# A change to a kernel

A Trainium2 kernel in Tile. Each change is traced through the code before it is run; then its result is given, and at the end why.

## The inputs

From the reference program:

~~~python
D_MODEL = 1024
BATCH = 1
SEQ = 256
DEPTH = 2
N_HEADS = 16
HEAD_DIM = D_MODEL // N_HEADS
D_FF = 4 * D_MODEL
N_A_LAYERS = DEPTH // 2
N_B_LAYERS = DEPTH - N_A_LAYERS
MOBA_BLOCK = 256
MOBA_TOPK = 3
MOBA_Q_CHUNK = 16
FOX_Q_BLOCK = 128
RMS_EPS = 1e-6
NEG_INF = -1e30
DEPTH_2 = 1
EXPAND = 2
D_MIX = EXPAND * D_MODEL
D_SSD = D_MIX // 2
D_MLA = D_MIX - D_SSD
SSD_HEAD_DIM = 64
SSD_HEADS = D_SSD // SSD_HEAD_DIM
SSD_GROUPS = 2
SSD_HPG = SSD_HEADS // SSD_GROUPS
SSD_STATE = 128
CONV_WIDTH = 4
CHUNK = 128
MLA_HEADS = 8
QK_NOPE = 64
QK_ROPE = 32
QK_DIM = QK_NOPE + QK_ROPE
V_HEAD = D_MLA // MLA_HEADS
Q_LORA = 384
KV_LORA = 256
ROPE_THETA = 10000.0
Q_BLOCK = 128
D_FF_2 = 2816
N_MOD = 9
EPS = 1e-6
D_CONV = D_SSD + 2 * SSD_GROUPS * SSD_STATE
IN_WIDTHS = (D_SSD, D_SSD, SSD_GROUPS * SSD_STATE, SSD_GROUPS * SSD_STATE,
             SSD_HEADS, Q_LORA, KV_LORA, QK_ROPE)
D_IN_PROJ = sum(IN_WIDTHS)
IN_SPLITS = tuple(int(v) for v in np.cumsum(IN_WIDTHS)[:-1])
def setup_inputs(seed=0):
    out = dict(first_inputs(seed))
    for name, value in second_inputs(seed + 1).items():
        if name != "x":
            out[name + "_2"] = value
    return out
def setup_inputs(seed=0):
    import zlib
    import numpy as np
    out = dict(_drawn_inputs(seed))
    spreads = {}
    factors = {'attn_norm': 8.0,
     'kv_norm': 8.0,
     'mlp_norm': 3.275,
     'final_norm': 2.708,
     'conv_b_2': 7.442,
     'd_skip_2': 7.442,
     'ssd_norm_w_2': 3.302,
     'q_norm_w_2': 8.0,
     'kv_norm_w_2': 3.142,
     'mla_norm_w_2': 3.257,
     'norm_ffn2_2': 3.438}
    for name, (base, spread) in spreads.items():
        noise = np.random.default_rng([zlib.crc32(name.encode()), seed]).standard_normal(out[name].shape)
        drawn = base * np.exp(spread * noise) if base else spread * noise
        out[name] = __import__('jax').numpy.asarray(drawn.astype(out[name].dtype))
    for name, factor in factors.items():
        out[name] = (out[name] * factor).astype(out[name].dtype)
    return out
~~~

## The kernel

This version passes the check below. Parts that the changes do not touch are left out, as marked.

~~~python
import math
from contextlib import ExitStack
import concourse.bass as bass
import concourse.tile as tile
from concourse import mybir
from concourse._compat import with_exitstack
from concourse.bass_isa import ReduceOp
F32 = mybir.dt.float32
F32R = mybir.dt.float32r
I32 = mybir.dt.int32
AF = mybir.ActivationFunctionType
OP = mybir.AluOpType
AX = mybir.AxisListType
S = 256
# ... lines 15 to 18 left out
TP = 128
# ... lines 20 to 23 left out
def kernel_body(ctx: ExitStack, tc: tile.TileContext, a: dict, out: bass.AP):
    nc = tc.nc
    PE, ACT, DVE, POOL = nc.tensor, nc.scalar, nc.vector, nc.gpsimd
# ... lines 27 to 38 left out
    cbp = pool("cbp", 3)
    dram = pool("dram", 1, space=bass.MemoryType.DRAM)
    psa = pool("psa", 4, space=bass.MemoryType.PSUM)
    psm = pool("psm", 4, space=bass.MemoryType.PSUM)
    ctx.enter_context(tc.manual_schedule())
    def acc_ps(shape=(TP, 512)):
# ... lines 45 to 51 stand in the diff
        return b4.tile(list(shape), dt, tag="b", name=name)
    def tt(shape, name="t", dt=F32):
        return tiny.tile(list(shape), dt, tag="t", name=name)
    def f(ap):
        return ap.bitcast(F32)
    def tok(t):
        return slice(t * TP, (t + 1) * TP)
    def cols(s):
        return slice(s * 512, (s + 1) * 512)
    sides = []
    def start(gen):
        s = [gen, 1]
        sides.append(s)
        return s
# ... lines 66 to 70 left out
    def tick():
        for s in list(sides):
            s[1] -= 1
            if s[1] <= 0:
                advance(s)
    def finish(*some):
        while any(s in sides for s in some):
            for s in some:
                if s in sides:
                    advance(s)
    def after_all(*some):
        while any(s in sides for s in some):
# ... lines 83 to 85 left out
    at = {"dma": 0, "prep": 0, "live": 0}
# ... lines 87 to 90 left out
    def slab(w, r0, nk, c0, n, gain=None, m=None, early=0):
        m = m or max(1, 1024 // n)
        got = []
# ... lines 94 to 102 left out
    def load_ahead(most=RB):
        while at["dma"] < min(len(plan), at["prep"] + most):
# ... lines 105 to 109 left out
            else:
                w, r, m, c0, n = e[:5]
# ... lines 112 to 121 left out
    def prepare():
# ... lines 123 to 125 left out
        if e[0] is None:
# ... lines 127 to 129 left out
        if e[6]:
            ready[i] = []
            for k in range(m):
                hi, lo = pair("q", (TP, n))
                ACT.copy(hi, raw[:, k])
                POOL.tensor_tensor(lo, raw[:, k], f(hi), op=OP.subtract)
                ready[i].append((hi, lo))
            return
        hi = whp.tile([TP, m, n], F32R, tag="wh", name="wh")
        lo = whp.tile([TP, m, n], F32R, tag="wl", name="wl")
        if gain is None:
            ACT.copy(hi, raw)
            (POOL if i in on_pool else DVE).tensor_tensor(lo, raw, f(hi), op=OP.subtract)
        else:
            for k in range(m):
                ACT.mul(hi[:, k], raw[:, k], gain[k])
                DVE.scalar_tensor_tensor(out=lo[:, k], in0=raw[:, k], scalar=gain[k], in1=f(hi[:, k]),
                                         op0=OP.mult, op1=OP.subtract)
        ready[i] = [(hi[:, k], lo[:, k]) for k in range(m)]
        at["live"] += 1
    def take(i):
        load_ahead()
        more = 0 if hold else 2 if i else 1
        while at["prep"] < len(plan):
            e = plan[at["prep"]]
            if at["prep"] > i:
                early = e[0] is not None and e[6]
                if not more or not (early or at["live"] < WB):
                    break
                more -= e[0] is not None and not early
            prepare()
            load_ahead()
        return ready[i]
    def done(i):
        ready.pop(i)
# ... lines 165 to 171 stand in the diff
            PE.matmul(p, lhsT=xh, rhs=wl, start=False, stop=False)
            PE.matmul(p, lhsT=xl, rhs=wh, start=False, stop=last and n == len(ws) - 1)
    def by_token(idx, xs, ps, first=True, last=True, token_first=False, after=None, before=None):
        at_k = [sum(plan[i][2] for i in idx[:n]) for n in range(len(idx))]
        order = [(n, t) for t in range(2) for n in range(len(idx))] if token_first else \
            [(n, t) for n in range(len(idx)) for t in range(2)]
        for n, t in order:
            if before is not None:
                before(t, at_k[n])
            ws = take(idx[n])
            part(ps[t], xs(t)[at_k[n]:at_k[n] + len(ws)], ws, first and n == 0,
                 last(t, n) if callable(last) else last and n == len(idx) - 1)
            if t == 1:
                done(idx[n])
            if after is not None and n == len(idx) - 1:
                after(t)
            tick()
    def by_feature(idx, xT, ps, before=None):
        k = 0
        for i in idx:
# ... lines 192 to 198 stand in the diff
                    PE.matmul(o, lhsT=wh[:, c], rhs=xh, start=k == 0 and n % 2 == 0, stop=False)
                    PE.matmul(o, lhsT=wh[:, c], rhs=xl, start=False, stop=False)
                    PE.matmul(o, lhsT=wl[:, c], rhs=xh, start=False, stop=k == 7 and n % 2 == 1)
                k += 1
                if k % 2:
# ... lines 204 to 209 stand in the diff
        ACT.copy(hi, src)
        DVE.tensor_tensor(lo, src, f(hi), op=OP.subtract)
    def transposed_into(hi, lo, blocks):
        p = mm_ps((TP, len(blocks), TP))
        for j, b in enumerate(blocks):
            PE.transpose(p[:, j, :], b, ident)
        split(hi, lo, p)
    def blocks(x, n=4):
        return [x[:, k * TP:(k + 1) * TP] for k in range(n)]
    def transposed(bl, tag):
        hi, lo = pair(tag, (TP, len(bl), TP))
# ... lines 221 to 232 stand in the diff
        return [(hi[:, j, :], lo[:, j, :]) for j in range(2)]
    def by_block(hT):
        return lambda t: [(x[:, tok(t)], y[:, tok(t)]) for x, y in hT]
    def square_sum(ss, i, x, n):
        junk = sb("ra", name="junk")
        ACT.activation(out=junk[:, 0:x.shape[1]], in_=x, func=AF.Square, scale=n ** -0.5, accum_out=ss[:, i:i + 1])
    def mean_square(parts, n, eps=EPS):
        ss = tt((TP, 2), "ss")
        for i, x in enumerate(parts):
            square_sum(ss, i, x, n)
        return total(ss, len(parts), eps)
    def total(ss, n, eps):
        v = tt((TP, 1), "v")
        if n == 2:
            POOL.tensor_scalar(v, ss[:, 0:1], ss[:, 1:2], eps, op0=OP.add, op1=OP.add)
        else:
            POOL.tensor_scalar(v, ss[:, 0:1], eps, None, op0=OP.add)
        return v
    def rsqrt(v):
        y = tt((TP, 1), "y")
        POOL.tensor_tensor(y, v, minus_half, op=OP.pow)
# ... lines 254 to 261 left out
    def log1p_of(e, shape):
        z = tt(shape, "z")
        q = tt(shape, "q")
        DVE.tensor_scalar(q, e, 2.0, None, op0=OP.add)
        DVE.reciprocal(q, q)
        DVE.tensor_tensor(z, e, q, op=OP.mult)
        DVE.tensor_tensor(q, z, z, op=OP.mult)
        r = tt(shape, "r")
        DVE.tensor_scalar(r, q, 1.0 / 17, None, op0=OP.mult)
        for c in (15, 13, 11, 9, 7, 5, 3):
            DVE.scalar_tensor_tensor(out=r, in0=r, scalar=1.0 / c, in1=q, op0=OP.add, op1=OP.mult)
        DVE.scalar_tensor_tensor(out=r, in0=r, scalar=1.0, in1=z, op0=OP.add, op1=OP.mult)
        DVE.tensor_scalar(r, r, 2.0, None, op0=OP.mult)
# ... lines 275 to 277 left out
    POOL.affine_select(out=ident, in_=ident, pattern=[[-1, TP]], compare_op=OP.not_equal,
                       fill=1.0, base=0, channel_multiplier=1)
    minus_half = const.tile([TP, 1], F32)
    POOL.memset(minus_half, -0.5)
    h = [res.tile([TP, D], F32, name=f"h{t}") for t in range(2)]
    def columns(n, parts, queue):
        rows = sb("ra", (TP, TP), name="rows")
        r = 0
        for src in parts:
# ... lines 287 to 290 left out
        p = mm_ps((TP, n))
        PE.transpose(p, rows[0:n, :], ident[0:n, 0:n])
# ... lines 293 to 296 left out
    def keep_warm(n):
        p = mm_ps((TP, TP))
        for _ in range(n):
            PE.transpose(p, ident, ident)
    keep_warm(10)
    cols0 = columns(16, [a["attn_norm"].rearrange("l (k p) -> (l k) p", p=TP)], nc.scalar)
    nc.sync.dma_start(h[0][:, cols(0)], a["x"][0, tok(0), cols(0)])
    g_attn = [col_list(cols0, 0, 8), col_list(cols0, 8, 8)]
    cols1 = const.tile([TP, 24], F32)
    cols2 = const.tile([TP, 89], F32)
    g_mlp = [col_list(cols1, 0, 8), col_list(cols1, 8, 8)]
    g_kv = col_list(cols1, 16, 8)
    def plan_attention(qkv, w_o):
        ids = {}
        for g in range(2):
            for n in ((2, 0, 1) if g == 0 else (0, 1, 2)):
                w, c0, gain = qkv[n]
                ids["qkv"[n], g] = slab(w, 0, 8, c0 + g * 512, 512, gain)
        for g in range(2):
            for s in range(2):
                ids["o", g, s] = slab(w_o, g * 512, 4, s * 512, 512)
# ... lines 318 to 336 stand in the diff
    M0 = plan_hidden([(a["w_up"][0], g_mlp[0])], a["w_down"][0], MLP_CUTS, 0.5, after=1)
    A1 = plan_attention([(a["fox_w_q"][0], 0, g_attn[1]), (a["w_kv"], 0, g_kv), (a["w_kv"], D, g_kv)], a["w_o"][1])
    M1 = plan_hidden([(a["w_up"][1], g_mlp[1])], a["w_down"][1], MLP_CUTS, 0.45)
    F1 = plan_hidden([(a["ffn1_w_gate_2"][0], None), (a["ffn1_w_up_2"][0], None)], a["ffn1_w_down_2"][0], FFN_CUTS,
                     0.55, 3)
    X = {"dt": slab(w_in, 0, 8, 2560, 400, early=3), "ckv": slab(w_in, 0, 8, 2960, 288, m=2),
         "bc": slab(w_in, 0, 8, D + 1024, 512)}
    for hf in range(2):
        X["uq", hf] = slab(a["w_uq_2"][0], 0, 3, hf * 384, 384, col_list(cols2, 60, 3))
        for q in range(2):
            X["ukv", hf, q] = slab(a["w_ukv_2"][0], 0, 2, hf * 768 + q * 384, 384, col_list(cols2, 63, 2))
# ... lines 348 to 351 left out
    for n, (r0, c) in enumerate(((D, 73), (D + 512, 77), (0, 65), (512, 69))):
        for s in range(2):
            X["out", n, s] = slab(w_out, r0, 4, s * 512, 512, col_list(cols2, c, 4))
    F2 = plan_hidden([(a["ffn2_w_gate_2"][0], None), (a["ffn2_w_up_2"][0], None)], a["ffn2_w_down_2"][0], FFN_CUTS,
                     0.3, 3)
    load_ahead(1)
    nc.sync.dma_start(h[1][:, cols(0)], a["x"][0, tok(1), cols(0)])
    load_ahead(2)
    for t in range(2):
        nc.sync.dma_start(h[t][:, cols(1)], a["x"][0, tok(t), cols(1)])
    load_ahead()
    ones = const.tile([TP, TP], F32)
    POOL.memset(ones, 1.0)
    upper = const.tile([TP, TP], F32)
    POOL.affine_select(out=upper, in_=ones, pattern=[[1, TP]], compare_op=OP.is_ge,
                       fill=0.0, base=0, channel_multiplier=-1)
    after = const.tile([TP, TP], F32)
    POOL.affine_select(out=after, in_=ones, pattern=[[-1, TP]], compare_op=OP.is_gt,
                       fill=0.0, base=0, channel_multiplier=1)
    dist = const.tile([TP, S], F32)
    POOL.iota(dist, pattern=[[-1, S]], base=TP, channel_multiplier=1, allow_small_or_imprecise_dtypes=True)
    POOL.affine_select(out=dist, in_=dist, pattern=[[-1, S]], compare_op=OP.is_ge, fill=1e32,
                       base=TP, channel_multiplier=1)
    mask = const.tile([TP, S], F32)
    POOL.memset(mask, 0.0)
    POOL.affine_select(out=mask, in_=mask, pattern=[[-1, S]], compare_op=OP.is_ge, fill=NEG,
                       base=TP, channel_multiplier=1)
    ada = {}
    def ada_begin(n):
        acc = adap.tile([TP, 512], F32, tag="ada", name="ada")
# ... lines 382 to 385 left out
    def ada_step(raw, j, half, kk):
# ... lines 387 to 391 left out
        acc = ada["acc"]
# ... lines 393 to 410 left out
                g = row_bc(norm2[j // 3][cols(s)], 512, sb("rb", name="gn"), nc.sync)
# ... lines 412 to 419 left out
    def attention(halves_, scores, biased, values, put, ready_v=lambda: True, pace=None, give=None):
        sc, pT = {}, {}
        spacing, waits = pace[0], pace[1:]
        def half(s):
# ... lines 424 to 426 left out
            pr = sb("pr", (TP, nh, (t + 1) * TP))
# ... lines 428 to 445 left out
            o = sb("pT", (TP, nh * (t + 1), TP))
# ... lines 447 to 457 left out
        def weigh(i, o_T, rs):
            t, nh = halves_[i][:2]
            vs = values(i)
# ... lines 461 to 465 left out
        parts, s, due = [], 0, 0
# ... lines 467 to 484 left out
    HALVES = [(0, 4, 0, 0), (0, 4, 0, 1), (1, 2, 0, 0), (1, 2, 0, 1), (1, 2, 4, 0), (1, 2, 4, 1)]
    def heads_attention(g, q, k, v, bias, mixT):
# ... lines 487 to 489 left out
        def scores(i):
            t, nh, h0, half = HALVES[i]
            got = [mm_ps((TP, nh, (t + 1) * TP)) for _ in range(2)]
            for j in range(nh):
                blk, b = divmod(h0 // 2 + j, 2)
                for e in range(2):
                    r = slice(64 * e, 64 * e + 64)
                    PE.matmul(got[e][:, j, :], lhsT=q[blk][r, b, tok(t)], rhs=k[blk][r, b, 0:(t + 1) * TP],
                              start=True, stop=bias is None)
                if bias is not None:
                    for e in range(2):
                        PE.matmul(got[e][:, j, :], lhsT=bias["of"][g][64 * e:64 * e + 48, h0 + e + 2 * j, :],
                                  rhs=bias["key"][64 * e:64 * e + 48, 0:(t + 1) * TP], start=False, stop=True)
            return {i: got[0], i + 1: got[1]}
        def biased(i, pr, sc):
            t, nh = HALVES[i][:2]
            if bias is None:
                d = dist if t == 1 else dist[:, TP:S]
                for j in range(nh):
                    slope = 2.0 ** (-8.0 * (8 * g + head(i, j) + 1) / H)
                    DVE.scalar_tensor_tensor(out=pr[:, j, :], in0=d, scalar=-8.0 * slope, in1=sc[:, j, :],
                                             op0=OP.mult, op1=OP.add)
                return 0.125
            mk = mask[:, TP:S] if t == 0 else mask
            for j in range(nh):
                hd = 8 * g + head(i, j)
                DVE.scalar_tensor_tensor(out=pr[:, j, :], in0=sc[:, j, :], scalar=bias["query"][:, t, hd:hd + 1], in1=mk,
                                         op0=OP.add, op1=OP.add)
            return 0.125
        def give(i, pT):
            t, nh, h0, _ = HALVES[i]
            o = mm_ps((TP, nh, TP))
            for j in range(nh):
                for kb in range(t + 1):
                    for e in range(2):
                        c = (h0 + 2 * j + e) * 64
                        PE.matmul(o[64 * e:64 * e + 64, j, :], lhsT=v[kb][:, c:c + 64],
                                  rhs=pT[e][:, j * (t + 1) + kb, :], start=kb == 0, stop=kb == t)
            if mix[t] is None:
                mix[t] = pair("m", (TP, 4, TP))
            hi, lo = (x[:, h0 // 2:h0 // 2 + nh, :] for x in mix[t])
            split(hi, lo, o)
            if h0 // 2 + nh == 4:
                mixT[t] += [tuple(x[:, k, :] for x in mix[t]) for k in range(4)]
        def run():
# ... lines 535 to 541 stand in the diff
        rt = []
        def roots(ps, v):
            finish(*squares)
            for t in range(2):
                rstd.append(rsqrt(vs[t][0]))
            yield 2
            ys = []
            for t in range(2):
                y = sb("ra", (TP, TP), name="rstdb")
                DVE.tensor_copy(y, rstd[t].to_broadcast([TP, TP]))
                ys.append(y)
            yield 4
            p = mm_ps((TP, S))
            for t in range(2):
                PE.transpose(p[:, tok(t)], ys[t], ident)
            r = sb("rr", (TP, S), name="rrow")
            ACT.copy(r, p)
            rrow.append(r)
# ... lines 560 to 562 left out
        def values(g, v):
            ps = [acc_ps() for _ in range(2)]
            def before0(t, k):
                if g == 0:
                    before(t, k)
                    if t == 1 and k == 4:
                        rt.append(start(roots(ps, v)))
                        if layer == 1:
                            start_bias()
            by_token(ids["v", g], lambda t: by_t(xT, t), ps, before=before0,
                     after=lambda t: g and evacuate(t, ps, v))
        def evacuate(t, ps, v):
            o = sb("q", name="vtok")
            ACT.mul(o, ps[t], rstd[t])
            v.append(o)
        def queries(n, g, before=()):
            ps = [acc_ps((TP, 2, S)) for _ in range(2)]
            by_feature(ids[n, g], xT, ps)
            finish(*before)
            got = []
            for p in ps:
                o = sb("q", (TP, 2, S), name=n + "T")
                DVE.tensor_tensor(o, p, rrow[0].unsqueeze(1).to_broadcast([TP, 2, S]), op=OP.mult)
                got.append(o)
            return got
# ... lines 588 to 590 left out
        if layer == 1:
            bias = {"of": head_of}
        def start_bias():
            fb.append(start(forget_bias(xT, rstd, bias)))
        values(0, v[0])
        q = queries("q", 0, rt)
        k = queries("k", 0)
        finish(*fb)
        chain0 = start(heads_attention(0, q, k, v[0], bias, mixT[0]))
        q, k = queries("q", 1), queries("k", 1)
# ... lines 601 to 606 stand in the diff
        def last_mix(t):
            while len(mixT[1][t]) < 4:
                advance(chain1)
            return mixT[1][t]
        def update(t, s):
            DVE.tensor_tensor(h[t][:, cols(s)], acc[t][s], h[t][:, cols(s)], op=OP.add)
            next_chain(t, s)
        token_first([ids["o", 1, s] for s in range(2)], last_mix, acc, False, update, BY_HALF)
    def token_first(ids, xs, acc, first, update, order=None, tail=None):
        for t, s in order or ((0, 0), (0, 1), (1, 0), (1, 1)):
            if tail is not None and (t, s) == (1, 1):
                tail(ids[s], xs(t))
                return
            n = 0
            for i in ids[s]:
                ws = take(i)
                part(acc[t][s], xs(t)[n:n + len(ws)], ws, first and n == 0, i == ids[s][-1])
                n += len(ws)
                if t == 1:
                    done(i)
                if i == ids[s][-1]:
                    update(t, s)
                    if (t, s) == (0, 1) and not order:
                        hold.append(True)
                tick()
    def raw_chain(xT, ss, vs, first):
        chains = [[None, None], [None, None]]
        def chain(t, s):
            if s == 0:
                ss[t] = tt((TP, 2), "ss")
            if first:
# ... lines 638 to 643 left out
            if first:
                squares.append(start(square(t, s)))
            elif s == 1:
                vs[t].append(total(ss[t], 2, EPS))
        def square(t, s):
            yield 2
            square_sum(ss[t], s, h[t][:, cols(s)], D)
            if s == 1:
                vs[t].append(total(ss[t], 2, EPS))
        def go(t, s):
            chains[t][s] = start(chain(t, s))
        return chains, go
    def residual_chain(first=False):
        xT, vs = [], [[], []]
        chains, go = raw_chain(xT, [None, None], vs, first)
# ... lines 659 to 700 stand in the diff
            DVE.scalar_tensor_tensor(out=h[t][:, cols(s)], in0=p, scalar=r2[t], in1=h[t][:, cols(s)],
                                     op0=OP.mult, op1=OP.add)
            next_chain(t, s)
        hidden(plans, MLP_CUTS, up, update, order)
    def forget_bias(xT, rstd, bias):
# ... lines 706 to 712 stand in the diff
        fT = sb("ra", (H, S), name="fT")
        ACT.copy(fT, p)
        yield 3
        p = mm_ps((TP, 2, H))
        y = tt((TP, 2, H), "fy")
        for t in range(2):
            PE.transpose(p[:, t, :], fT[:, tok(t)], ident[0:H, 0:H])
        for t in range(2):
            DVE.scalar_tensor_tensor(out=y[:, t, :], in0=p[:, t, :], scalar=rstd[t], in1=bf_bc,
                                     op0=OP.mult, op1=OP.add)
        e = tt((TP, 2, H), "fe")
        DVE.scalar_tensor_tensor(out=e, in0=y, scalar=-1.0, in1=y, op0=OP.mult, op1=OP.min)
# ... lines 725 to 728 left out
        DVE.scalar_tensor_tensor(out=lf, in0=y, scalar=0.0, in1=l1, op0=OP.min, op1=OP.subtract)
        lf8 = sb("ra", (TP, 2, TP), name="lf8")
        POOL.memset(lf8, 0.0)
# ... lines 732 to 734 left out
        p = mm_ps((TP, 2, H))
        pT = mm_ps((TP, S))
        for t in range(2):
            PE.matmul(p[:, t, :], lhsT=upper, rhs=lf[:, t, :], start=True, stop=t == 0)
            PE.matmul(pT[:, tok(t)], lhsT=lf8[:, t, :], rhs=upper, start=True, stop=t == 0)
            if t == 1:
                PE.matmul(p[:, t, :], lhsT=ones, rhs=lf[:, 0, :], start=False, stop=True)
                PE.matmul(pT[:, tok(t)], lhsT=lf8[:, 0, :], rhs=ones, start=False, stop=True)
        bias["query"] = c = const.tile([TP, 2, H], F32, name="c")
        ACT.mul(c, p, 8.0)
        bias["key"] = k = const.tile([TP, S], F32R, name="ck")
        ACT.copy(k, pT)
        for i in (32, 96):
            DVE.tensor_tensor(k[i:i + 32], pT[i:i + 32], f(k[i:i + 32]), op=OP.subtract)
    const_tiles = {n: const.tile([TP, H], F32, name=n) for n in ("bf_bc", "dtb_bc", "a_bc", "ds_bc")}
    bf_bc, dtb_bc, a_bc, ds_bc = const_tiles.values()
    c_act = const.tile([TP, 8], F32)
    b_ada = const.tile([TP, 256], F32)
# ... lines 753 to 766 stand in the diff
    head_of = []
    def heads_of():
        e = tt((TP, H), "e")
        POOL.tensor_tensor(e, ident[:, 0:H], ident[:, 32:32 + H], op=OP.add)
        for i in (64, 96):
            POOL.tensor_tensor(e, e, ident[:, i:i + H], op=OP.add)
        for g in range(2):
            x = big((TP, 8, TP), "of", F32R)
            POOL.tensor_copy(x, e[:, 8 * g:8 * g + 8].unsqueeze(2).to_broadcast([TP, 8, TP]))
            head_of.append(x)
    def setup():
        yield 8
        yield from fill_columns(cols1, [a["mlp_norm"].rearrange("l (k p) -> (l k) p", p=TP),
                                        a["kv_norm"].rearrange("(k p) -> k p", p=TP)])
        raw = sb("rb", (TP, 8, H), name="wf")
        nc.gpsimd.dma_start(raw, a["w_f"].rearrange("(k p) f -> p k f", p=TP))
        for n, t in (("b_f", bf_bc), ("dt_bias_2", dtb_bc), ("a_log_2", a_bc), ("d_skip_2", ds_bc)):
            row_bc(a[n] if n == "b_f" else a[n][0], H, t)
# ... lines 785 to 790 stand in the diff
        pos_i = tt((TP, 2), "pos_i", I32)
        nc.gpsimd.dma_start(pos_i, a["positions_2"].rearrange("o (t p) -> p (o t)", p=TP))
# ... lines 793 to 799 stand in the diff
        freq = tt((TP, 16), "freq")
        for i in range(16):
            POOL.memset(freq[:, i:i + 1], INV_FREQ[i])
        ang = tt((TP, 2, 16), "ang")
        turns = tt((TP, 2, 16), "turns")
        DVE.tensor_tensor(ang, pos.unsqueeze(2).to_broadcast([TP, 2, 16]),
                          freq.unsqueeze(1).to_broadcast([TP, 2, 16]), op=OP.mult)
        DVE.tensor_scalar(turns, ang, 1.0 / (2 * math.pi), 12582912.0, op0=OP.mult, op1=OP.add)
        DVE.tensor_scalar(turns, turns, 12582912.0, None, op0=OP.subtract)
        p1, p2 = 6.28125, 2029.0 / 2 ** 20
        for c in (p1, p2, 2 * math.pi - p1 - p2):
            DVE.scalar_tensor_tensor(out=ang, in0=turns, scalar=-c, in1=ang, op0=OP.mult, op1=OP.add)
        DVE.tensor_scalar(ang, ang, 3.1415925, -3.1415925, op0=OP.min, op1=OP.max)
        yield 1
        ACT.activation(out=c_act, in_=cols2[:, 81:89], func=AF.Silu)
        ACT.activation(out=sin, in_=ang, func=AF.Sin)
        DVE.scalar_tensor_tensor(out=ang, in0=ang, scalar=-1.0, in1=ang, op0=OP.mult, op1=OP.max)
        DVE.tensor_scalar(ang, ang, -1.0, math.pi / 2, op0=OP.mult, op1=OP.add)
        ACT.activation(out=cos, in_=ang, func=AF.Sin)
        ACT.activation(out=a_bc, in_=a_bc, func=AF.Exp)
    def modulated(xT, t, src, ys, r, shift):
        for s in range(2):
            DVE.scalar_tensor_tensor(out=ys[s], in0=src[s], scalar=r, in1=shift[:, cols(s)], op0=OP.mult, op1=OP.add)
# ... lines 823 to 826 left out
    def add_gated(acc, t, c, gate):
        y = sb("ra", (TP, c.stop - c.start), name="gated")
        DVE.tensor_tensor(y, acc, gate[:, c], op=OP.mult)
        DVE.tensor_tensor(h[t][:, c], h[t][:, c], y, op=OP.add)
    def norm_chain(shift, gain):
        xT, ss, ys, chains = [], [None, None], [[], []], [None, None]
        def part(t, s):
# ... lines 834 to 836 left out
            y = sb("rb", name="hn")
            DVE.tensor_tensor(y, h[t][:, cols(s)], gain[:, cols(s)], op=OP.mult)
            ys[t].append(y)
# ... lines 840 to 844 left out
        def go(t, s):
            chains[t] = start(part(t, s))
        return xT, chains, go
    def two_norms_chain(fin, shift, gain):
        xT, ss, su, u, chains = [], [None, None], [None, None], [[], []], [None, None]
        def part(t, s):
            if s == 0:
                ss[t], su[t] = tt((TP, 2), "ss"), tt((TP, 2), "su")
            y = sb("rb", name="u")
# ... lines 854 to 858 left out
            if s == 1:
# ... lines 860 to 862 left out
                rr, r = rsqrt(w), rsqrt(v)
                yield 1
                yield from modulated(xT, t, halves(h[t]), [sb("rb", name="hn") for _ in range(2)], rr, shift)
# ... lines 866 to 870 left out
        def go(t, s):
            chains[t] = start(part(t, s))
        return xT, chains, go
    def ready_tokens(chains):
        def before(t, k):
            finish(chains[t])
            if t == 1:
                hold.clear()
        return before
    def ffn(plans, xT, chains, gate, next_chain, between, tail=None):
        pending = []
        def first_up(ids):
            parts = [pair("m", (TP, 2, S)) for _ in range(2)]
            sg = []
            def gates(t):
                x = sb("ra", name="sg")
                ACT.activation(out=x, in_=ps[t], func=AF.Silu)
                sg.append(x)
            def chain(t, q):
                yield 4
                for i, (hi, lo) in enumerate(parts):
                    transposed_into(hi[:, :, tok(t)], lo[:, :, tok(t)], blocks(q)[2 * i:2 * i + 2])
            def products(t):
                q = sb("rb", name="gu")
                DVE.tensor_tensor(q, sg[t], ps[t], op=OP.mult)
                pending.append(start(chain(t, q)))
            ps = [mm_ps() for _ in range(2)]
            by_token(ids[0], lambda t: by_t(xT, t), ps, token_first=True,
                     before=ready_tokens(chains), after=gates)
            ps = [mm_ps() for _ in range(2)]
            by_token(ids[1], lambda t: by_t(xT, t), ps, token_first=True, after=products)
            return [(hi[:, j, :], lo[:, j, :]) for hi, lo in parts for j in range(2)]
        def up(j, ids):
# ... lines 904 to 928 stand in the diff
        hidden(plans, FFN_CUTS, up, update, None, tail)
    def rope(dst, src, t, n):
        c, s = (x[:, t, :].unsqueeze(1).to_broadcast([TP, n, 16]) for x in (cos, sin))
        u1, u2 = src[:, :, 0:16], src[:, :, 16:32]
        m = [trp.tile([TP, n, 16], F32, tag="tr", name="tr") for _ in range(4)]
        for o, u, w in ((m[0], u1, c), (m[1], u2, s), (m[2], u2, c), (m[3], u1, s)):
            DVE.tensor_tensor(o, u, w, op=OP.mult)
        DVE.tensor_tensor(dst[:, :, 0:16], m[0], m[1], op=OP.subtract)
        DVE.tensor_tensor(dst[:, :, 16:32], m[2], m[3], op=OP.add)
    def head_T(x, name):
        p = mm_ps((TP, 4, TP))
        for i in range(4):
            PE.transpose(p[0:96, i, :], x[:, i, :], ident)
        o = sb("q", (TP, 4, TP), name=name)
        ACT.copy(o[0:96], p[0:96])
        return o
    def mixer(xT, chains, gate, next_chain, between):
        kern = [col_list(cols2, w * 12, 12) for w in range(4)]
        kbias = col_list(cols2, 48, 12)
# ... lines 948 to 955 left out
        def steps():
# ... lines 957 to 961 left out
            DVE.scalar_tensor_tensor(out=dt, in0=dtr, scalar=0.0, in1=l1, op0=OP.max, op1=OP.add)
# ... lines 963 to 965 left out
            p = mm_ps((TP, 2, H))
            PE.matmul(p[:, 0, :], lhsT=after, rhs=dA[:, 0, :], start=True, stop=True)
# ... lines 968 to 978 left out
            x = sb("rb", (TP, 384), name="cq")
# ... lines 980 to 984 left out
            x = sb("rb", (TP, 288), name="ckv")
# ... lines 986 to 1005 left out
                th = sb("ra", (TP, 2, S), name="th")
# ... lines 1007 to 1014 left out
            xf = [sb("rb", (TP, 2, S), name="xf") for _ in range(2)]
# ... lines 1016 to 1027 left out
        ps = [acc_ps((TP, 2, S)) for _ in range(2)]
# ... lines 1029 to 1044 left out
                x = sb("rb", (TP, 4, 96), name="qtok")
# ... lines 1046 to 1048 left out
            ktok = [sb("rb", (TP, 4, 96), name="ktok") for _ in range(2)]
# ... lines 1050 to 1105 left out
        ps = [acc_ps((TP, 2, S)) for _ in range(2)]
# ... lines 1107 to 1109 left out
        ps = [acc_ps((TP, 2, S)) for _ in range(2)]
        by_feature(X["xs", 1], xT, ps)
        def ssd(g):
# ... lines 1113 to 1117 left out
            xd = sb("rb", name="xdd")
# ... lines 1119 to 1130 left out
            for s in range(len(units) + 2):
# ... lines 1132 to 1134 left out
                    m = sb("gm", (TP, 4, TP))
# ... lines 1136 to 1138 left out
                if s >= 2:
# ... lines 1140 to 1142 left out
                    for i in range(4):
                        c0 = (4 * b + i) * 64
# ... lines 1145 to 1158 left out
                    prev = sb("rb", name="prev")
# ... lines 1160 to 1163 left out
                    yo = sb("ra", (TP, 8, 64), name="yo")
# ... lines 1165 to 1201 left out
                th = sb("ra", name="th")
                ACT.activation(out=th, in_=psz[t], func=AF.Tanh, scale=0.5)
                y = sb("pT", name="sz")
# ... lines 1205 to 1210 left out
        acc = [[acc_ps() for _ in range(2)] for _ in range(2)]
        finish(*norms)
        for n in range(3):
            if n == 1:
                between()
# ... lines 1216 to 1218 left out
            for s in range(2):
                by_token(X["out", n, s], lambda t: src[t][4 * (n % 2):4 * (n % 2) + 4], [acc[t][s] for t in range(2)],
                         first=n == 0, last=False)
        def update(t, s):
            add_gated(acc[t][s], t, cols(s), gate)
            next_chain(t, s)
        def last_part(t):
            while len(yT[t]) < 8:
                advance(ssd1)
            return yT[t][4:8]
        token_first([X["out", 3, s] for s in range(2)], last_part, acc, False, update)
    for x, picks in ((A0["o", 0, 1], (0, 1)), (A0["o", 1, 1], (0, 1)), (A1["o", 0, 1], (0, 1)),
                     (A1["o", 1, 1], (0, 1)), (F1[0][0][0], (3,)), (X["bc"], (0, 1, 2)), (X["xs", 0], (0,)),
                     (X["xs", 1], (2, 3)), (X["z", 0], (0, 1, 2, 3)), (X["z", 1], (0, 1, 3)), (X["ckv"], (0,)),
                     (A0["o", 0, 0], (0, 1)), (A0["o", 1, 0], (0,)), (A1["o", 0, 0], (1,)), (A1["o", 1, 0], (1,)),
                     (F1[0][1][0], (0, 1)), (F2[0][0][0], (1,)), (F2[0][1][0], (1,)), (M0[1][-1][0], (1,)),
                     (F1[1][-1][0], (0,)), (F1[1][-1][1], (0, 1)), (F1[0][0][1], (0,)), (F2[0][0][1], (0, 3))):
        on_pool.update(x[n] for n in picks)
    keep = const
    squares = []
    xT, vs, chains, go = residual_chain(True)
    for t in range(2):
        for s in range(2):
            go(t, s)
    finish(chains[0][0])
    keep_warm(6)
    hold.append(True)
    take(A0["v", 0][0])
    hold.clear()
# ... lines 1248 to 1258 stand in the diff
    cur, nxt = nxt, residual_chain()
    attention_layer(1, A1, cur[0], cur[1], cur[2], nxt[3])
    cur = nxt
    mods, late = {}, {}
    def ahead1(j):
        if j in (3, 4, 5):
            mods[j - 3] = modulation(j - 3)
        elif j == 6:
            warm(AF.Silu)
# ... lines 1268 to 1276 left out
    def ahead3():
        mods.update((i, modulation(i)) for i in range(6, 8))
        late["ffn2"] = norm_chain(mods[6], mods[7])
    mixer(late["mix"][0], late["mix"][1], mods[5], lambda t, s: late["ffn2"][2](t, s), ahead3)
    def ahead4(j):
        if j == 4:
            mods[8] = modulation(8)
        elif j == 2:
            late["fin"] = row_bc(a["norm_final_2"], D, big(name="fin"))
    ss, z = [tt((TP, 3), "ss") for _ in range(2)], {}
    def last(t, n):
        yield 1
        v = total(ss[t], 2, EPS)
        if n == 3:
            DVE.tensor_tensor(v, v, ss[t][:, 2:3], op=OP.add)
        r = rsqrt(v)
        yield 2
        DVE.tensor_scalar(z[t, 1], z[t, 1], r, None, op0=OP.mult)
        nc.sync.dma_start(out[0, tok(t), cols(1)], z[t, 1])
# ... lines 1296 to 1298 left out
    def go_last(t, s, c=None):
# ... lines 1300 to 1302 left out
            z[t, s] = sb("rb", name="z")
        c0, n = c if c else (0, 512)
# ... lines 1305 to 1309 left out
    def tail(ids, xs):
        slabs = [take(i) for i in ids]
        for c0 in (0, 256):
# ... lines 1313 to 1330 left out
_OUTS = [((1, 256, 1024), 'float32')]
def kernel(**inputs):
# ... lines 1333 to 1344 left out
    for i, (shape, dtype) in enumerate(_OUTS):
        dt = _mybir.dt.from_np(_np.dtype(dtype))
        outs.append(nc.dram_tensor(f"out_{i}_dram", shape, dt, kind="ExternalOutput").ap())
# ... lines 1348 to 1350 left out
    got = tuple(r.results[0][f"out_{i}_dram"] for i in range(len(_OUTS)))
    return got[0]
~~~

## The check

Each version is built for the chip and then run in the instruction-level simulator with its race detector on. The run must end, and the outputs must be finite and agree with the reference within bounds. A version can fail by a data race, a semaphore race, a deadlock, NaN or inf, wrong values, a read of memory that it has not written, or a refusal by the build. The simulator fills memory that was never written with NaN and refuses most reads of bytes that still belong to an earlier tile. Tile gives a tile its slot at its first write; tiles of one tag take their slots in the order in which the code first writes them, while other ready work may be reordered; a deadlock over slots is found when the kernel is built.

## Change 1, to the kernel above

~~~diff
--- before.py
+++ after.py
@@ -45,7 +45,7 @@
         return psa.tile(list(shape), F32, tag="acc", name="acc")
     def mm_ps(shape=(TP, 512)):
         return psm.tile(list(shape), F32, tag="mm", name="mm")
-    BUFS = {"x": 4, "q": 12, "m": 10, "ra": 3, "rb": 6, "pr": 3, "pT": 4, "gm": 3, "rr": 1}
+    BUFS = {"x": 2, "q": 12, "m": 10, "ra": 3, "rb": 6, "pr": 3, "pT": 4, "gm": 3, "rr": 1}
     def sb(tag, shape=(TP, 512), dt=F32, name=None):
         return s2.tile(list(shape), dt, tag=tag, name=name or tag, bufs=BUFS[tag])
     def big(shape=(TP, D), name="b", dt=F32):
@@ -165,7 +165,7 @@
         if not plan[i][6]:
             at["live"] -= 1
     def by_t(xT, t):
-        return [(x[0][:, j, tok(t)], x[1][:, j, tok(t)]) for x in xT for j in range(4)]
+        return [(x[:, j, 0, tok(t)], x[:, j, 1, tok(t)]) for x in xT for j in range(4)]
     def part(p, xs, ws, first, last):
         for n, ((xh, xl), (wh, wl)) in enumerate(zip(xs, ws)):
             PE.matmul(p, lhsT=xh, rhs=wh, start=first and n == 0, stop=False)
@@ -192,7 +192,7 @@
             if before is not None:
                 before(k)
             for wh, wl in take(i):
-                xh, xl = (z[:, k % 4, :] for z in xT[k // 4])
+                xh, xl = (xT[k // 4][:, k % 4, e, :] for e in range(2))
                 for n in range(2 * len(ps)):
                     c = slice(n * TP, (n + 1) * TP)
                     o = ps[n // 2][:, n % 2, :]
@@ -204,6 +204,32 @@
                     tick()
             done(i)
             tick()
+    def by_halves(idx, xT, ps, before=None):
+        k = 0
+        for i in idx:
+            if before is not None:
+                before(k)
+            for wh, wl in take(i):
+                x = xT[k // 4][:, k % 4]
+                for n, p in enumerate(ps):
+                    c = slice(n * TP, (n + 1) * TP)
+                    PE.matmul(p, lhsT=wh[:, c], rhs=x, start=k == 0, stop=False)
+                    PE.matmul(p[:, 1, :], lhsT=wl[:, c], rhs=x[:, 0, :], start=False, stop=k == 7)
+                k += 1
+                if k % 2:
+                    tick()
+            done(i)
+            tick()
+    def sums(ps, name):
+        got = []
+        for i in range(0, len(ps), 2):
+            u = sb("ra", (TP, 2, S), name=name)
+            for j in range(2):
+                ACT.copy(u[:, j, :], ps[i + j][:, 1, :])
+            for j in range(2):
+                DVE.tensor_tensor(u[:, j, :], ps[i + j][:, 0, :], u[:, j, :], op=OP.add)
+            got.append(u)
+        return got
     def pair(tag, shape=(TP, 512)):
         return sb(tag, shape, F32R, tag + "h"), sb(tag, shape, F32R, tag + "l")
     def split(hi, lo, src):
@@ -221,12 +247,11 @@
         transposed_into(hi, lo, bl)
         return [(hi[:, j, :], lo[:, j, :]) for j in range(len(bl))]
     def new_xT():
-        return [pair("x", (TP, 4, S)) for _ in range(2)]
+        return [sb("x", (TP, 4, 2, S), F32R, "xT") for _ in range(2)]
     def into_xT(xT, t, s, bl):
         if not xT:
             xT += new_xT()
-        hi, lo = xT[s]
-        transposed_into(hi[:, :, tok(t)], lo[:, :, tok(t)], bl)
+        transposed_into(xT[s][:, :, 0, tok(t)], xT[s][:, :, 1, tok(t)], bl)
     def hidden_part(q):
         hi, lo = pair("m", (TP, 2, S))
         split(hi, lo, q)
@@ -318,19 +343,24 @@
         return ids
     def plan_hidden(ups, w_down, cuts, rate, early=0, after=0):
         up, down = [], []
-        for j in range(len(cuts) + 1):
+        for j, made in enumerate(hidden_order(cuts)):
             mixed["rate"] = rate if after < j < len(cuts) - 1 else 0.0
             if j < len(cuts):
                 c0, n = cuts[j]
                 up.append([slab(w, 0, 8, c0, n, g, m=2 if n == 512 else 4, early=early if j + i == 0 else 0)
                            for i, (w, g) in enumerate(ups)])
-            if j > 0:
-                c0, n = cuts[j - 1]
+            if made:
+                c0, n = cuts[made[0]][0], sum(cuts[i][1] for i in made)
                 down.append([slab(w_down, c0, n // TP, s * 512, 512) for s in range(2)])
         mixed.update(rate=0.0, due=0.0)
         return up, down
+    def hidden_order(cuts):
+        n = len(cuts)
+        if cuts[-1][1] == 512:
+            return [[j - 1] if j else [] for j in range(n + 1)]
+        return [[j - 1] if 0 < j < n - 2 else [] for j in range(n - 1)] + [[n - 3], [n - 2, n - 1]]
     MLP_CUTS = [(j * 512, 512) for j in range(8)]
-    FFN_CUTS = [(0, 512), (2560, 256)] + [(j * 512, 512) for j in range(1, 5)]
+    FFN_CUTS = [(0, 512)] + [(512 + j * 256, 256) for j in range(9)]
     wq = a["moba_w_qkv"][0]
     w_in, w_out = a["w_in_2"][0], a["w_out_2"][0]
     A0 = plan_attention([(wq, n * D, g_attn[0]) for n in range(3)], a["w_o"][0])
@@ -535,7 +565,7 @@
             yield 3
             yield from attention(HALVES, scores, biased, None, None, lambda: len(v) == 2, PACE[g], give)
         return run()
-    def attention_layer(layer, ids, xT, vs, chains, next_chain):
+    def attention_layer(layer, ids, xT, vs, chains, next_chain, between=lambda: None):
         rstd, rrow = [], []
         def before(t, k):
             finish(chains[t][k // 4])
@@ -601,6 +631,7 @@
         chain1 = start(heads_attention(1, q, k, v[1], bias, mixT[1]))
         values(1, v[1])
         finish(chain0)
+        between()
         acc = [[acc_ps() for _ in range(2)] for _ in range(2)]
         for s in range(2):
             by_token(ids["o", 0, s], lambda t: mixT[0][t], [acc[t][s] for t in range(2)], last=False)
@@ -659,42 +690,45 @@
         return xT, vs, chains, go
     def hidden(plans, cuts, up, update, order=None, tail=None):
         acc = [[None, None], [None, None]]
-        made = None
+        made = []
         ups, downs = plans
-        for j in range(len(cuts) + 1):
-            new = up(j, ups[j]) if j < len(cuts) else None
+        downs = list(downs)
+        for j, some in enumerate(hidden_order(cuts)):
+            if j < len(cuts):
+                made.append(up(j, ups[j]))
             if j == 1:
                 acc = [[acc_ps() for _ in range(2)] for _ in range(2)]
-            if 0 < j < len(cuts):
+            if not some:
+                continue
+            hT = sum((made[i] for i in some), [])
+            down = downs.pop(0)
+            if downs:
                 for s in range(2):
-                    apart = tail is not None and j == len(cuts) - 1 and s == 1
-                    by_token(downs[j - 1][s], by_block(made), [acc[t][s] for t in range(2)], first=j == 1,
-                             last=(lambda t, n: t == 1 and n == len(downs[j - 1][s]) - 1) if apart else False)
-            elif j == len(cuts):
+                    apart = tail is not None and len(downs) == 1 and s == 1
+                    by_token(down[s], by_block(hT), [acc[t][s] for t in range(2)], first=some[0] == 0,
+                             last=(lambda t, n: t == 1 and n == len(down[s]) - 1) if apart else False)
+            else:
                 if tail is not None:
                     update(1, 1, acc[1][1])
-                token_first(downs[j - 1], by_block(made), acc, False, lambda t, s: update(t, s, acc[t][s]),
-                            order, tail)
-            made = new
+                token_first(down, by_block(hT), acc, False, lambda t, s: update(t, s, acc[t][s]), order, tail)
     def mlp(layer, plans, xT, vs, chains, next_chain, between=lambda j: None, order=BY_HALF):
         r2 = [None, None]
         def up(j, ids):
             between(j)
-            ps = [mm_ps((TP, 2, S)) for _ in range(2)]
+            ps = [(mm_ps if j else acc_ps)((TP, 2, S)) for _ in range(4)]
             def before(k):
                 if j == 0:
                     finish(chains[0][k // 4], chains[1][k // 4])
-            by_feature(ids[0], xT, ps, before)
+            by_halves(ids[0], xT, ps, before)
             if j == 0:
                 for t in range(2):
                     r2[t] = tt((TP, 1), "r2")
                     DVE.reciprocal(r2[t], vs[t][0])
             hT = []
-            for p in ps:
-                r = sb("ra", (TP, 2, S), name="relu")
-                ACT.activation(out=r, in_=p, func=AF.Relu)
+            for u in sums(ps, "up"):
                 q = sb("rb", (TP, 2, S), name="sq")
-                DVE.tensor_tensor(q, r, p, op=OP.mult)
+                ACT.activation(out=u, in_=u, func=AF.Relu)
+                POOL.tensor_tensor(q, u, u, op=OP.mult)
                 hT += hidden_part(q)
             return hT
         def update(t, s, p):
@@ -706,7 +740,7 @@
         yield 2
         p = mm_ps((H, S))
         for k in range(8):
-            xh, xl = (z[:, k % 4, :] for z in xT[k // 4])
+            xh, xl = (xT[k // 4][:, k % 4, e, :] for e in range(2))
             PE.matmul(p, lhsT=wf[0][:, k], rhs=xh, start=k == 0, stop=False)
             PE.matmul(p, lhsT=wf[0][:, k], rhs=xl, start=False, stop=False)
             PE.matmul(p, lhsT=wf[1][:, k], rhs=xh, start=False, stop=k == 7)
@@ -753,14 +787,18 @@
     sin = const.tile([TP, 2, 16], F32)
     cos = const.tile([TP, 2, 16], F32)
     wf = [const.tile([TP, 8, H], F32R, name=n) for n in ("wfh", "wfl")]
-    def fill_columns(c, parts):
+    def fill_columns(c, parts, go=None):
         rows = sb("rb", (TP, TP), name="rows")
         r = 0
         for src in parts:
             m = src.shape[0]
             nc.gpsimd.dma_start(rows[r:r + m, :], src)
             r += m
-        yield 12
+        if go is None:
+            yield 12
+        else:
+            while not go:
+                yield 1
         p = mm_ps((TP, r))
         PE.transpose(p, rows[0:r, :], ident[0:r, 0:r])
         DVE.tensor_copy(c, p)
@@ -785,6 +823,7 @@
         POOL.tensor_tensor(raw, raw, cols1[:, 16:24].unsqueeze(2).to_broadcast([TP, 8, H]), op=OP.mult)
         POOL.tensor_copy(wf[0], raw)
         POOL.tensor_tensor(wf[1], raw, f(wf[0]), op=OP.subtract)
+    first_mlp = []
     def setup2():
         POOL.memset(b_ada, 0.0)
         nc.gpsimd.dma_start(b_ada[0:36, :], a["b_ada_2"].rearrange("o (k p) -> (o k) p", p=256))
@@ -793,7 +832,7 @@
         by_row = [a["conv_w_2"][0].rearrange("w (k p) -> (w k) p", p=TP)] + \
             [a[n][0].rearrange("(k p) -> k p", p=TP)
              for n in ("conv_b_2", "q_norm_w_2", "kv_norm_w_2", "ssd_norm_w_2", "mla_norm_w_2", "c_2")]
-        yield from fill_columns(cols2, by_row)
+        yield from fill_columns(cols2, by_row, first_mlp)
         POOL.tensor_scalar(cols2[:, 0:60], cols2[:, 0:60], 0.5, None, op0=OP.mult)
         pos = tt((TP, 2), "pos")
         POOL.tensor_copy(pos, pos_i)
@@ -904,25 +943,20 @@
             between(j)
             if j == 0:
                 return first_up(ids)
-            n = FFN_CUTS[j][1]
-            ps = [mm_ps((TP, 2, S)) for _ in range(n // S)]
-            by_feature(ids[0], xT, ps)
-            sg = []
-            for p in ps:
-                x = sb("ra", (TP, 2, S), name="sg")
-                ACT.activation(out=x, in_=p, func=AF.Silu)
-                sg.append(x)
+            banks = acc_ps if j == 1 else mm_ps
+            ps = [banks((TP, 2, S)) for _ in range(2)]
+            by_halves(ids[0], xT, ps)
+            sg, = sums(ps, "sg")
+            ACT.activation(out=sg, in_=sg, func=AF.Silu)
             if j == len(FFN_CUTS) - 1:
                 warm(AF.Exp)
-            ps = [mm_ps((TP, 2, S)) for _ in range(n // S)]
-            by_feature(ids[1], xT, ps)
+            ps = [banks((TP, 2, S)) for _ in range(2)]
+            by_halves(ids[1], xT, ps)
             finish(*pending)
-            hT = []
-            for x, p in zip(sg, ps):
-                q = sb("rb", (TP, 2, S), name="gu")
-                DVE.tensor_tensor(q, x, p, op=OP.mult)
-                hT += hidden_part(q)
-            return hT
+            u, = sums(ps, "up")
+            q = sb("rb", (TP, 2, S), name="gu")
+            POOL.tensor_tensor(q, sg, u, op=OP.mult)
+            return hidden_part(q)
         def update(t, s, p):
             add_gated(p, t, cols(s), gate() if callable(gate) else gate)
             next_chain(t, s)
@@ -1248,11 +1282,11 @@
     finish(chains[1][0])
     start(setup())
     nxt = residual_chain()
-    attention_layer(0, A0, xT, vs, chains, nxt[3])
+    attention_layer(0, A0, xT, vs, chains, nxt[3], lambda: start(setup2()))
     cur, nxt = nxt, residual_chain()
     def ahead0(j):
         if j == 0:
-            start(setup2())
+            first_mlp.append(True)
         elif j == 5:
             heads_of()
     mlp(0, M0, cur[0], cur[1], cur[2], nxt[3], ahead0)
~~~

### Trace

1. The hunks in order.
- `BUFS`: tag `x` goes from 4 slots to 2.
- `by_t`, `by_feature`, `forget_bias`: index a joined hi/lo tile `(TP, 4, 2, S)`.
- `by_halves` and `sums` are new. They use PSUM tiles `(TP, 2, S)`, tag `ra`, ACT and DVE.
- `new_xT`/`into_xT`: two joined tiles replace two pairs.
- `plan_hidden`, `hidden_order`, `FFN_CUTS`, `hidden`: ten FFN cuts, with the last two sharing one down product.
- `attention_layer` gains `between`.
- `mlp`: four PSUM tiles per up, from `acc_ps` at j = 0 and `mm_ps` after. The square moves to POOL.
- `fill_columns`/`setup2`: the PE transpose waits for `first_mlp`, and `setup2` starts earlier.
- `ffn` up: 256-wide, two tiles per product, from `acc_ps` at j = 1. The product moves to POOL.

2. The `x` tiles. Before: 4 slots of 4·256·4 = 4096 bytes per partition. Now: 2 slots of 4·2·256·4 = 8192. Both make 16 KiB and hold one whole xT. `transposed_into(xT[s][:, :, 0, tok(t)], xT[s][:, :, 1, tok(t)], bl)` passes two `[128, 4, 128]` views, matching the PSUM shape. `by_t` and `by_feature` read the same index, 0 for hi and 1 for lo. All four (t, s) writes cover the tile. This closes.

3. `by_halves` arithmetic. `rhs=x` is `[128, 2, 256]`, 512 fp32 columns, so the output is one 2 KiB bank, the limit stated by the Trainium skill's PSUM page. At k = 0 the start flag covers the whole bank: half 0 gets wh·xh and half 1 gets wh·xl. Then `p[:, 1, :]` adds wl·xh. Does a later start in the same bank erase this? No: `start=k == 0` occurs once per tile, and the wl matmul has `start=False`. The last matmul of each tile, at k = 7, carries the stop. That stop names only half 1. The PSUM page says `last_mm` has no observable effect on hardware, so on the chip half 0 is not left incomplete by it. The sum of the halves is the former three-product sum.

4. `sums`. ACT copies `ps[:, 1, :]` into `u`, and DVE adds `ps[:, 0, :]` and `u` in place. There is one PSUM input, which is legal, and both writes to `u[:, j, :]` are complete. POOL reads only `u` and `sg` and writes `q`, all in SBUF, so the rule that GpSimd cannot touch PSUM is kept. Tag `ra` has 3 slots: `mlp` holds two `u`, `ffn` holds `sg` and one `u`. No slot wait points at a later instruction here.

5. Plan order against use. MLP: n = 8, last width 512, so the order is [], [0], ..., [7], as before. FFN: n = 10, giving j = 0 [], j = 1..7 [0]..[6], j = 8 [], j = 9 [7], j = 10 [8, 9]. `plan_hidden` and `hidden` walk the same list, up before down. There are nine down entries and nine pops. The last starts at row 512 + 7·256 = 2304 and has 512 rows, ending at 2816. `made[8] + made[9]` gives four k blocks for its two slabs. The starts run 0, 512, 768, ..., 2560, so no row is missed.

6. Slots of tag `m`, 10. MLP: four tiles per up and two generations, 8. FFN at j = 9: cuts 7, 8 and 9 with two tiles each, 6; at j = 1: 4 + 2. This fits.

7. `on_pool` indices. `F1[0][1][0], (0, 1)`: 8/4 = 2 slabs. `F1[1][-1][1], (0, 1)`: 512 rows, 2 slabs. `F2[0][0][1], (0, 3)`: 4 slabs. No index runs out.

8. The `apart` case. `len(downs) == 1` after the pop marks the down of cut 7, the last but one. Its s = 1 group for t = 1 is stopped, then `update(1, 1, acc[1][1])` reads it. The tail still gets two slabs and four blocks. This is the former pattern.

9. PSUM slots in MLP. For j ≥ 1 one up holds all four `mm` slots. Could a side generator write a fifth `mm` tile during `by_halves`? That would put a PE write ahead of the matmuls that must finish before a slot is freed, a deadlock. The known sides are these.
- Residual chains: finished by `before` at j = 0, where the up uses `acc_ps`.
- `setup2`: `first_mlp.append(True)` comes in `between(0)`. The first tick after it reaches `p = mm_ps((TP, r))`, still at j = 0.
- `heads_of`: POOL only.
- Next-layer chains: begun in `token_first`, after the last up.

Ada steps and `modulation` have their inner lines left out. Whether they take an `mm` slot in mid-product is not shown.

10. `acc` slots. Up(0) takes four after the attention's four are read by `update`, which its chains already need. Up(1) uses `mm`; then the four `acc` tiles are first written after `sums` of up(0) has read the old ones. FFN j = 1 takes 2 + 2 `acc` tiles, leaving `mm` for the `pending` transposes, and `finish(*pending)` ends those before j = 2. From j = 2, gates and ups take two `mm` each and two slots of older products are drained. This closes.

11. The earlier `setup2`. It starts after `finish(chain0)`. The row parts are 48 + 12 + 3 + 2 + 8 + 8 + 8 = 89, matching `cols2`. Its `rows` tile keeps one of six `rb` slots, and `pos_i` keeps one `t` slot, until the first MLP. Does something before then need those slots back? The printed remainder of the attention layer uses `q`, `m`, `pT`, `pr` and `ra`, with no printed `rb` writer there. The size of `tiny` is left out; `rstd` is already held across most of chain 0 on the same tag. The generator loops with `yield 1`, so nothing blocks on it. `c_act` and `cols2` are written at j = 0, while M0's mixed pieces begin at j = 2 (`after=1`).

12. Mixed pieces against modulation. F1 slabs at a nonzero rate: before, 8 + 10 + 12 + 12 = 42; now 8 + 6·6 + 4 = 48. So F1 offers more pieces in total. F2 before j = 4 has 20 slabs against 30, with more pieces already placed by F1. The exact need stands in left-out lines and gives no finding.

13. Weighing. No printed line reads unwritten bytes, breaks an operand rule or changes the sums. The riskiest new access is the PE transpose of `setup2` against MLP ups that hold every `mm` slot. It is closed by `while not go:` together with `first_mlp.append(True)` at j = 0, where the up tiles come from `acc_ps`. The residual risk is a slot deadlock through a left-out user of `mm` or `tiny`. The forecast is a pass.

Verdict before the run: it passes the check (chance of passing: 77 in 100).

### Result

The version passed the check. It also gave the right result on a Trainium2 chip.

## Why change 1 passed

A near version was refused by the build:

~~~text
AssertionError: tensor_tensor: in0 and in1 cannot both be in PSUM; an instruction reads at most one non-scalar input from PSUM (copy one to SBUF first)
  line 734, in mlp: hidden(plans, MLP_CUTS, up, update, order)
  line 695, in hidden: made.append(up(j, ups[j]))
  line 725, in up: for u in sums(ps, "up"):
  line 228, in sums: DVE.tensor_tensor(u[:, j, :], ps[i + j][:, 0, :], ps[i + j][:, 1, :], op=OP.add)
~~~

From that version to this one (the hunks that bear on the fault; 10 others are left out):

~~~diff
--- before.py
+++ after.py
@@ -226,5 +226,7 @@
             u = sb("ra", (TP, 2, S), name=name)
             for j in range(2):
-                DVE.tensor_tensor(u[:, j, :], ps[i + j][:, 0, :], ps[i + j][:, 1, :], op=OP.add)
+                ACT.copy(u[:, j, :], ps[i + j][:, 1, :])
+            for j in range(2):
+                DVE.tensor_tensor(u[:, j, :], ps[i + j][:, 0, :], u[:, j, :], op=OP.add)
             got.append(u)
         return got
~~~

The place that most easily breaks is the sum in `sums`: `by_halves` leaves wh·xh in `ps[i + j][:, 0, :]` and wh·xl + wl·xh in `ps[i + j][:, 1, :]`, both in PSUM. The line that keeps it legal is `ACT.copy(u[:, j, :], ps[i + j][:, 1, :])`. It moves one half to the SBUF tile `u`, so the later `DVE.tensor_tensor` has one PSUM input.

The near version added the two PSUM halves directly. Its message names that line, reached through `for u in sums(ps, "up")`, and states the deciding rule: at most one non-scalar input from PSUM. The Trainium skill's PSUM page gives the same limit, adding that on the chip the second input reads as zeros with no error. The message therefore guards a real wrong result; running the near version on the chip was not run.

The sum lands in the SBUF tile `u` in both versions, so what follows it in this version reads SBUF: Relu on `u`, then `POOL.tensor_tensor(q, u, u, op=OP.mult)`, where GpSimd has no PSUM access.

The near version differs in 10 other hunks too, which are not printed. The build stopped in `sums`, so what those edits do by themselves was not run.

The trace in hindsight. Step 4 decided the point that the near version failed on: it counted "one PSUM input" in the DVE sum and kept Pool's operands in SBUF. Step 13 ranked the `setup2` transpose as the riskiest access instead; no run isolates that danger.

Recounting agrees: 89 rows, nine downs, a last start of 2304 with 512 rows, and 48 slabs against 42.

Steps 9, 11 and 12 rested partly on left-out lines: the inner lines of the ada steps and `modulation`, and the size of `tiny`. The pass settles those doubts for this version: no slot deadlock arose and the mixed pieces sufficed.

To carry over. When a change packs two partial products into halves of one PSUM tile, check the instruction that adds them: a VectorE instruction may take only one tensor input from PSUM, so for a `tensor_tensor` of the two halves one half must first be copied to SBUF.
